# A change to a kernel

A Trainium2 kernel in raw Bass. Each change is traced through the code before it is run; then its result is given, and at the end why.

## The inputs

From the reference program:

~~~python
D_MODEL = 1024
BATCH = 1
SEQ = 256
DEPTH = 2
HEAD_DIM = 64
D_MIX = D_MODEL
CONV_WIDTH = D_MIX // 2
N_CONV_GROUPS = CONV_WIDTH // HEAD_DIM
ATTN_WIDTH = D_MIX - CONV_WIDTH
N_Q_HEADS = ATTN_WIDTH // HEAD_DIM
N_KV_GROUPS = 2
Q_PER_KV = N_Q_HEADS // N_KV_GROUPS
KV_WIDTH = N_KV_GROUPS * HEAD_DIM
N_GATES = 3
CMP_LEN = 32
CMP_STRIDE = 16
CMP_HIDDEN = 256
SLC_LEN = 64
SLC_TOPK = 16
WINDOW = 512
Q_CHUNK = 32
ROPE_THETA = 500000.0
ROPE_DIM = HEAD_DIM // 4
CONV_K = 3
FFN_CONV_K = 3
D_FF = 2816
ALPHA = (2.0 * DEPTH) ** 0.25
BETA = (8.0 * DEPTH) ** -0.25
NEG = -1e30
BIG = 1e9
kernel_name = 'hymba_shortconv_nsa_convffn_deepnorm'
_drawn_inputs = setup_inputs
def setup_inputs(seed: int = 0) -> dict:
    key = jax.random.key(seed)
    ks = jax.random.split(key, 20)
    _, in_cols = _in_split_points()
    nrm = lambda k, shape, s: jax.random.normal(k, shape, jnp.float32) * s
    L = DEPTH
    return {
        'x': nrm(ks[0], (BATCH, SEQ, D_MODEL), 1.0),
        'w_in': nrm(ks[1], (L, D_MODEL, in_cols), D_MODEL ** -0.5),
        'short_conv_w': nrm(ks[2], (L, CONV_K, CONV_WIDTH), CONV_K ** -0.5),
        'cmp_pe': nrm(ks[3], (L, 2, CMP_LEN, HEAD_DIM), 0.02),
        'cmp_w1': nrm(ks[4], (L, 2, CMP_LEN * HEAD_DIM, CMP_HIDDEN), (CMP_LEN * HEAD_DIM) ** -0.5),
        'cmp_b1': nrm(ks[5], (L, 2, CMP_HIDDEN), 0.01),
        'cmp_w2': nrm(ks[6], (L, 2, CMP_HIDDEN, HEAD_DIM), CMP_HIDDEN ** -0.5),
        'cmp_b2': nrm(ks[7], (L, 2, HEAD_DIM), 0.01),
        'head_norm_g': 1.0 + nrm(ks[8], (L, D_MIX), 0.02),
        'w_out': nrm(ks[9], (L, D_MIX, D_MODEL), BETA * D_MIX ** -0.5),
        'ln1_g': 1.0 + nrm(ks[10], (L, D_MODEL), 0.02),
        'ln1_b': nrm(ks[11], (L, D_MODEL), 0.01),
        'w_up': nrm(ks[12], (L, D_MODEL, 2 * D_FF), D_MODEL ** -0.5),
        'ffn_conv_w': nrm(ks[13], (L, FFN_CONV_K, 2 * D_FF), FFN_CONV_K ** -0.5),
        'ffn_conv_b': nrm(ks[14], (L, 2 * D_FF), 0.01),
        'w_down': nrm(ks[15], (L, D_FF, D_MODEL), BETA * D_FF ** -0.5),
        'ln2_g': 1.0 + nrm(ks[16], (L, D_MODEL), 0.02),
        'ln2_b': nrm(ks[17], (L, D_MODEL), 0.01),
    }
def setup_inputs(seed=0):
    import zlib
    import numpy as np
    out = dict(_drawn_inputs(seed))
    spreads = {}
    factors = {'cmp_pe': 6.867,
     'cmp_b1': 8.0,
     'cmp_b2': 7.064,
     'head_norm_g': 5.526,
     'ln1_b': 3.385,
     'ffn_conv_b': 8.0,
     'ln2_b': 3.494}
    for name, (base, spread) in spreads.items():
        noise = np.random.default_rng([zlib.crc32(name.encode()), seed]).standard_normal(out[name].shape)
        drawn = base * np.exp(spread * noise) if base else spread * noise
        out[name] = __import__('jax').numpy.asarray(drawn.astype(out[name].dtype))
    for name, factor in factors.items():
        out[name] = (out[name] * factor).astype(out[name].dtype)
    return out
~~~

## The kernel

This version passes the check below. Parts that the changes do not touch are left out, as marked.

~~~python
from contextlib import ExitStack
import concourse.bass as bass
import numpy as np
from concourse import mybir
P = 128
D_MODEL, SEQ, DEPTH, HEAD = 1024, 256, 2, 64
KT = D_MODEL // P
TT = SEQ // P
CONV_W, ATTN_W, KV_W = 512, 512, 128
NH, NG = ATTN_W // HEAD, 2
NPAIR = NH // NG
ROPE = HEAD // 4
NBLK = SEQ // 16 - 1
# ... lines 14 to 18 left out
SCALE = HEAD ** -0.5
MASKED = -1e30
Q0, KV0, KW0, G0COL = 3 * CONV_W, 3 * CONV_W + ATTN_W, 3 * CONV_W + ATTN_W + 4 * KV_W, 3 * CONV_W + ATTN_W + 6 * KV_W
NGATE = NH * 3
# ... lines 23 to 33 left out
C_ID, C_CM, C_CC, C_SS = 0, 128, 256, 288
C_MA, C_M01, C_BM, C_BLK = 320, 350, 380, 388
C_ALL = C_BLK + 2
def shape_constants():
# ... lines 38 to 41 left out
    half = ROPE // 2
    inv_freq = (500000.0 ** (-(np.arange(half, dtype=np.float32) * 2.0 / ROPE))).astype(np.float32)
# ... lines 44 to 52 left out
    c[:, C_BM:C_BM + NH] = NPAIR * (pos % NG) + pos // NG == np.arange(NH)[None]
    c[:, C_BLK:C_BLK + 2] = (p[:, None] // HEAD == np.arange(2)[None]) / HEAD
    return c
class Chain:
    def __init__(self, eng, sem):
        self.eng, self.sem, self.k = eng, sem, 0
    def mark(self, ins):
        ins.then_inc(self.sem, 1)
        self.k += 1
    def wait(self):
        self.eng.wait_ge(self.sem, self.k)
def att_units():
    out = []
    for t in range(TT):
        for br in range(2):
            n = NPAIR // (t + 1)
            for part in range(t + 1):
                for g in range(NG):
                    out.append((br, t, g, range(part * n, part * n + n), t + 1))
# ... lines 72 to 80 left out
def build(nc, x, w_in, short_conv_w, cmp_pe, cmp_w1, cmp_b1, cmp_w2, cmp_b2, head_norm_g, w_out, ln1_g, ln1_b,
          w_up, ffn_conv_w, ffn_conv_b, w_down, ln2_g, ln2_b, consts, out):
    fp32, f32r, bf16 = mybir.dt.float32, mybir.dt.float32r, mybir.dt.bfloat16
    ALU, ACT, AX = mybir.AluOpType, mybir.ActivationFunctionType, mybir.AxisListType
    with ExitStack() as ctx:
        def sb(name, shape, dt=fp32):
            return ctx.enter_context(nc.sbuf_tensor(name, shape, dt))
        def sem(name):
            return ctx.enter_context(nc.semaphore(name))
# ... lines 90 to 94 left out
        xh, xl = xx[:, :, 0], xx[:, :, 1]
# ... lines 96 to 100 left out
        ident = cst[:, C_ID:C_ID + P]
# ... lines 102 to 104 left out
        neg_half = sb("neg_half", [P, 1])
# ... lines 106 to 114 left out
        qkv = sb("qkv", [P, TT, 20 * HEAD])
        ln_par = qkv[:, :, :].rearrange("p t f -> p (t f)")[:, 0:2 * D_MODEL].rearrange("p (a f) -> p a f", a=2)
        work = sb("work", [P, 2048])
        acc = work[:, 0:1024].rearrange("p (t f) -> p t f", t=TT)
        part = work[:, 1024:2048].rearrange("p (t f) -> p t f", t=TT)
        ffn_y = work[:].rearrange("p (s v c n) -> p s v c n", s=2, v=2, c=2)
        w2 = sb("w2", [P, 2, 2, HEAD])
        b2 = sb("b2", [1, 2, HEAD])
# ... lines 123 to 125 left out
        blocks = [part[:, :, :].rearrange("p t f -> p (t f)")[:, 480 * kv:480 * (kv + 1)]
                  .rearrange("p (j b) -> p j b", j=NJ) for kv in range(2)]
        hid = sb("hid", [P, CMP_HID])
        cprobs = part[:, 1, 0:TT * NH * NBLK]
# ... lines 130 to 133 left out
        hv = sb("hv", [P, 2, NH * NBLK])
        kcTh = sb("kcTh", [P, NG, NBLK], f32r)
        kcTl = sb("kcTl", [P, NG, NBLK], f32r)
        vbd = stage[0:NH * NBLK, :].rearrange("p (h d) -> p h d", h=NH)
# ... lines 138 to 140 left out
        cmax = sb("cmax", [P, TT * NH])
        nmax = sb("nmax", [P, 2, NPAIR])
        rsum = sb("rsum", [P, 3, TT, NH])
        coef = sb("coef", [P, 3, TT, NH])
        mstat = sb("mstat", [P, TT, NH])
        mroot = sb("mroot", [P, TT, NH])
# ... lines 147 to 149 left out
        up_y = conv_o
        conv_sq = sb("conv_sq", [P, 2, SEQ])
        rope_a, rope_b = (conv_sq[:, n, 0:14 * ROPE].rearrange("p (h d) -> p h d", h=14) for n in range(2))
        cstat = sb("cstat", [P, 2, TT, 4])
        croot = sb("croot", [P, 2, TT, 4])
        last_hTh, last_hTl = qTh[:, 0:2, :], qTl[:, 0:2, :]
        conv_mh, conv_ml = hTh, hTl
        blocks_h, blocks_l = ([a[:, kv].rearrange("p c n -> p (c n)")[:, 0:480].rearrange("p (j b) -> p j b", j=NJ)
                               for kv in range(2)] for a in (hTh, hTl))
        stats = sb("stats", [P, TT, 2, 6])
# ... lines 160 to 166 stand in the diff
        raw_in = [sem(f"raw_in{i}") for i in range(RAWS)]
        split_done = [sem(f"split_done{i}") for i in range(RAWS)]
        slot_free = [sem(f"slot_free{i}") for i in range(SLOTS)]
        hi_done = sem("hi_done")
        x_in = [[sem(f"x_in{t}{b}") for b in range(2)] for t in range(TT)]
        ident_in, first_in = sem("ident_in"), sem("first_in")
        first_hi, first_lo = [sem("first_hi0"), sem("first_hi1")], [sem("first_lo0"), sem("first_lo1")]
        const_in, par_in, gate_in = sem("const_in"), sem("par_in"), sem("gate_in")
        ln_in, out_done, stage_free = sem("ln_in"), sem("out_done"), sem("stage_free")
        warm_ready = sem("warm_ready")
# ... lines 177 to 191 left out
        att_ss, att_root, att_ready, mixT_done = sem("att_ss"), sem("att_root"), sem("att_ready"), sem("mixT_done")
        c_copied, z_done, y_init, conv_tapped = sem("c_copied"), sem("z_done"), sem("y_init"), sem("conv_tapped")
        conv_out, sq_done, ms_used = sem("conv_out"), sem("sq_done"), sem("ms_used")
        ms_read, conv_root, bc_done, conv_norm = sem("ms_read"), sem("conv_root"), sem("bc_done"), sem("conv_norm")
        mix_hi, mix_lo, y1_done = sem("mix_hi"), sem("mix_lo"), sem("y1_done")
        ln_stats, ln_root = sem("ln_stats"), sem("ln_root")
        step_par_in, fy_init = sem("step_par_in"), sem("fy_init")
        fy_mid, fy_done = sem("fy_mid"), sem("fy_done")
        up_half, up_low, up_sum = sem("up_half"), sem("up_low"), sem("up_sum")
        rows_done, rows_copied, rows_T = sem("rows_done"), sem("rows_copied"), sem("rows_T")
# ... lines 202 to 208 stand in the diff
            return up_y[:, 2 * v + c, :] if joined(s) else bank[4 + 2 * odd + v][:, SEQ * c:SEQ * (c + 1)]
        def sums_before(L, s):
            return 4 * (L * (STEPS - JOINED) + s - JOINED)
        def xT_turn(L, t, b):
            return 4 * L + (2 * t + b if L else t + 2 * b) + 1
        def out_unit_of(k):
            return U_OUT + (0, 3, 1, 2)[k // 2]
        def mix_turn(L, j, t=0):
            if j < 4:
                return 12 * L + (j + 1 if j < 2 else j + 5)
            return 12 * L + j + (5 if t else -1)
        def raw_round(L, u, i=0):
            return (L * NU + u) // RAWS + 2 * i
        def slot_round(L, u, i=0):
            return (L * NU + u) // SLOTS + i
        def unit_used(eng, L, u, i=0):
            eng.wait_ge(slot_free[slot_of(L, u)], CREDIT + slot_round(L, u, i) + 1)
        def split_hi(act, L, u, i=0):
# ... lines 227 to 229 left out
        def split_lo(eng, L, u, i=0):
# ... lines 231 to 240 left out
        def bcast(ap, axis, shape):
            return ap.unsqueeze(axis).to_broadcast(shape)
        def settled(eng):
            eng.sem_inc(passed, 1)
        block = ctx.enter_context(nc.Block())
        @block.sync
        def _(sp):
            def load(L, u, i, src, **view):
# ... lines 249 to 252 left out
                settled(sp)
# ... lines 254 to 259 left out
            def load_w1(L, kv):
                for half, u in enumerate(W1_U[kv]):
                    src = cmp_w1[bass.ds(L, 1), kv, P * 8 * half:P * 8 * (half + 1), :].rearrange("o (j p) n -> p (o j) n", p=P)
# ... lines 263 to 272 left out
            for L in range(DEPTH):
# ... lines 274 to 276 left out
                if L == 0:
                    for half, landed in enumerate((first_in, raw_in[0])):
                        src = of(w_in, 0)[2 * P * half:2 * P * (half + 1), Q0:Q0 + 512].rearrange("(k p) n -> p k n", p=P)
                        sp.dma_start(raw[0][:, 1024 * half:1024 * (half + 1)].rearrange("p (k n) -> p k n", k=2), src).then_inc(landed, 16)
                        load_x(half, 0)
# ... lines 282 to 326 left out
        def _(act):
            for free in slot_free:
                act.sem_inc(free, CREDIT)
            act.dma_start(ident, consts[:, C_ID:C_ID + P]).then_inc(ident_in, 16)
            act.dma_start(cst[:, P:], consts[:, P:]).then_inc(const_in, 16)
            def first_high(u, half):
                act.wait_ge(first_in if u + half == 0 else raw_in[u], 16)
                cols = slice(1024 * half, 1024 * (half + 1))
                nc.scalar.activation(ring_hi[u][:, cols], raw[u][:, cols], ACT.Copy).then_inc((first_hi[u], hi_done)[half], 1)
            def x_high(L, banks, t, done, hi, halves=(0, 1)):
                for b in halves:
                    act.wait_ge(done, xT_turn(L, t, b) if done is xT_done else 4 * L + 2 * t + b + 1)
                    nc.scalar.activation(xh[:, 4 * b:4 * b + 4, P * t:P * (t + 1)],
# ... lines 340 to 415 left out
                nc.scalar.activation(cprobs, cprobs, ACT.Exp, scale=SCALE).then_inc(cexp_done, 1)
            def copy_cmp(L):
                act.wait_ge(vc_done, 2 * L + 2)
                nc.scalar.activation(acc[:, 1, :], bank[CMP_BANK][:], ACT.Copy).then_inc(vc_copied, 1)
            def mix_high(j, dst, src):
                nc.scalar.activation(dst, src, ACT.Copy, scale=par[:, j:j + 1]).then_inc(mix_hi, 1)
            def mix_conv(L, pair):
                act.wait_ge(conv_norm, 2 * L + pair + 1)
                for m in range(2):
                    mix_high(2 * pair + m, conv_mh[:, pair, m, :], conv_o[:, 2 * pair + m, :])
# ... lines 426 to 432 stand in the diff
            def copy_rows(L, t):
                for v in range(2):
                    if t == 0:
                        act.wait_ge(rows_done, 2 * L + v + 1)
                    else:
                        unit_used(act, L, U_FFN + v)
                    cols = slice(SEQ * v, SEQ * (v + 1))
                    nc.scalar.activation(probs[t][:, cols], bank[ROWS_BANK[t] + v][:, 0:SEQ], ACT.Copy).then_inc(rows_copied, 1)
            def ffn_step(L, s, odd, value, gate, h_user, units, dst=None):
                G = L * STEPS + s
# ... lines 443 to 481 left out
            for L in range(DEPTH):
                if L == 0:
# ... lines 484 to 488 left out
                    for half in range(2):
                        first_high(1, half)
# ... lines 491 to 532 left out
                for g in range(NG):
                    rows = slice(HEAD * g, HEAD * (g + 1))
# ... lines 535 to 574 left out
                for a, w in enumerate((ln1_g, ln1_b)):
                    act.dma_start(ln_par[:, a, :], w[bass.ds(L, 1)].to_broadcast([P, D_MODEL])).then_inc(ln_in, 16)
# ... lines 577 to 583 left out
                for a, w in enumerate((ln2_g, ln2_b)):
                    act.dma_start(ln_par[:, a, :], w[bass.ds(L, 1)].to_broadcast([P, D_MODEL])).then_inc(ln_in, 16)
# ... lines 586 to 592 left out
                    ffn_step(L, 2 * i + 3, 1, (26, i), (27, i), (28, i), [(L, 32, i), (L, 33, i), (L, 34, i)])
                    ffn_step(L, 2 * i + 4, 0, (29, i), (30, i), (31, i), [(L, 35, i), (L, 36, i), (L, 37, i)])
                last = (STEPS - 5) // 2
                following = [(L + 1, u) for u in range(3)] if L + 1 < DEPTH else []
                ffn_step(L, STEPS - 2, 1, (26, last), (27, last), (28, last), [(L, NU - 2), (L, NU - 1)] + following[0:1])
                ffn_step(L, STEPS - 1, 0, (29, last), (30, last), None, (following[1:2] or [None]) + [None] + following[2:3], last_hTh)
        @block.gpsimd
        def _(pool):
            nc.gpsimd.memset(neg_half[:], -0.5).then_inc(const_ready, 1)
            nc.gpsimd.memset(kcTl[:].bitcast(fp32), 0.0).then_inc(const_ready, 1)
# ... lines 603 to 624 stand in the diff
                                      ffn_par[:, bass.ds(s, 1)].rearrange("p o v c k -> p (o v c k)"))\
                    .then_inc(step_par_in, 1)
# ... lines 627 to 637 stand in the diff
                for t in range(TT):
                    deviation(L, 0, t)
                for s in range(3):
                    next_params(L, s, s % 2)
                with pool.Fori(0, (STEPS - 5) // 2) as i:
                    for odd in range(2):
                        next_params(L, 2 * i + 3 + odd, 1 - odd)
                for t in range(TT):
                    deviation(L, 1, t)
        @block.vector
        def _(dve):
# ... lines 649 to 654 left out
            def first_low(u, half):
                if half == 0:
# ... lines 657 to 659 left out
                cols = slice(1024 * half, 1024 * (half + 1))
                V.tensor_tensor(ring_lo[u][:, cols], raw[u][:, cols], ring_hi[u][:, cols].bitcast(fp32),
                                ALU.subtract).then_inc((first_lo[u], split_done[u])[half], 1)
            def masks():
                dve.wait_ge(ident_in, 16)
                V.tensor_copy(ident_b[:], ident).then_inc(masks_ready, 1)
# ... lines 666 to 668 left out
            def x_low(L, banks, t, hi, lo, halves=(0, 1)):
                for b in halves:
                    dve.wait_ge(hi, xT_turn(L, t, b) if hi is xT_hi else 4 * L + 2 * t + b + 1)
                    dst = slice(4 * b, 4 * b + 4), slice(P * t, P * (t + 1))
                    V.tensor_tensor(xl[:, dst[0], dst[1]], bank[banks[t] + b][:].rearrange("p (k n) -> p k n", k=4),
                                    xh[:, dst[0], dst[1]].bitcast(fp32), ALU.subtract).then_inc(lo, 1)
            def rope(L, t, chain):
                dve.wait_ge(qkv_copied, 6 * L + 5 + t)
                head = qkv[:, t, 0:14 * HEAD].rearrange("p (h d) -> p h d", d=HEAD)
# ... lines 678 to 681 left out
                V.tensor_tensor(rope_a, head[:, :, 0:16], cc, ALU.mult)
                V.tensor_tensor(rope_b[:, :, 0:8], head[:, :, 8:16], bcast(ss[:, 0:8], 1, [P, 14, 8]), ALU.mult)
                chain.mark(V.tensor_tensor(rope_b[:, :, 8:16], head[:, :, 0:8], bcast(ss[:, 8:16], 1, [P, 14, 8]), ALU.mult))
                chain.wait()
                V.tensor_tensor(head[:, :, 0:16], rope_a, rope_b, ALU.add).then_inc(rope_done, 1)
            def conv_taps(L, pair, chain):
                dve.wait_ge(y_init, 2 * L + pair + 1)
                for back in (1, 2):
                    if back == 2:
                        chain.wait()
                    for m in range(2):
                        tap = 8 + (2 - back) * 4 + 2 * pair + m
                        ins = V.scalar_tensor_tensor(conv_y[:, m, back:], conv_z[:, m, 0:SEQ - back], par[:, tap:tap + 1],
                                                     conv_y[:, m, back:], ALU.mult, ALU.add)
                    if back == 1:
                        chain.mark(ins)
                    else:
                        ins.then_inc(conv_tapped, 1)
            def conv_product(L, pair):
                dve.wait_ge(conv_tapped, 2 * L + pair + 1)
                unit_used(dve, L, CONV_U[3 * pair + 2])
                V.tensor_tensor(conv_o[:, 2 * pair:2 * pair + 2, :].rearrange("p c n -> p (c n)"),
                                conv_y[:].rearrange("p c n -> p (c n)"), bank[4 + pair][:], ALU.mult).then_inc(conv_out, 1)
            def conv_gate(L, pair):
# ... lines 706 to 708 left out
                V.tensor_tensor(z, z, bank[5][:], ALU.mult).then_inc(z_done, 1)
            def hidden(L, kv, chain):
# ... lines 711 to 713 left out
                for h in range(2):
                    b1 = par[:, 20 + 2 * kv + h:21 + 2 * kv + h]
                    ins = V.tensor_scalar(hx[:, h, :], bank[2 + kv][:, 256 + 32 * h:286 + 32 * h], b1, None, ALU.add)
                chain.mark(ins)
                chain.wait()
                chain.mark(V.tensor_tensor(hu[:], hx[:], hx[:], ALU.mult))
                chain.wait()
                c = float(np.sqrt(2.0 / np.pi))
                chain.mark(V.tensor_scalar(hu[:], hu[:], 0.044715 * c, c, ALU.mult, ALU.add))
                chain.wait()
                V.tensor_tensor(hu[:], hu[:], hx[:], ALU.mult).then_inc(tanh_in, 1)
                dve.wait_ge(tanh_done, 2 * L + kv + 1)
                chain.mark(V.tensor_scalar(ht[:], ht[:], 0.5, 0.5, ALU.mult, ALU.add))
                chain.wait()
                if kv == 0:
                    V.tensor_tensor(hk[:], ht[:], hx[:], ALU.mult).then_inc(hid_ready, 1)
                else:
                    chain.mark(V.tensor_tensor(ht[:], ht[:], hx[:], ALU.mult))
                    chain.wait()
# ... lines 733 to 736 left out
            def maxima(L, n, chain):
# ... lines 738 to 740 left out
                chain.mark(V.tensor_reduce(smax[:, n, 0:nh], bank[n % 2][:].rearrange("p (h k) -> p h k", h=nh), AX.X, ALU.max))
                chain.wait()
                V.tensor_scalar(nmax[:, n % 2, 0:nh], smax[:, n, 0:nh], -SCALE, None, ALU.mult).then_inc(max_done, 1)
# ... lines 744 to 748 left out
            def factors(L, og, chain):
                t, br = og // 2, og % 2
                dve.wait_ge(exp_done, N_ATT * L + O_READY[og])
                chain.wait()
                chain.mark(V.tensor_tensor(coef[:, br, t, :], rsum[:, br, t, :],
                                           egate[:, t, :].rearrange("p (h b) -> p b h", b=3)[:, (br + 1) % 3, :], ALU.mult))
                chain.wait()
                chain.mark(V.reciprocal(coef[:, br, t, :], coef[:, br, t, :]))
            def weigh(L, og, chain):
                t, br = og // 2, og % 2
                dve.wait_ge(pv_done, N_ATT * L + O_READY[og])
                chain.wait()
                dst = part[:, 0, :] if og else acc[:, t, :]
                V.tensor_tensor(dst.rearrange("p (h d) -> p h d", h=NH), bank[2][:].rearrange("p (h d) -> p h d", h=NH),
                                bcast(coef[:, br, t, :], 2, [P, NH, HEAD]), ALU.mult).then_inc(o_read, 1)
            def gather(L, og, chain):
# ... lines 765 to 768 left out
                ins = V.tensor_tensor(acc[:, t, :], acc[:, t, :], part[:, 0, :], ALU.add)
                if og == 3:
                    ins.then_inc(att_summed, 1)
                else:
                    chain.mark(ins)
            def softmax_cmp(L, chain):
                sc = cprobs.rearrange("p (t h c) -> p t h c", t=TT, h=NH)
                scores = bank[CMP_BANK][:, 0:TT * NH * NBLK].rearrange("p (t h c) -> p t h c", t=TT, h=NH)
                dve.wait_ge(cs_done, 2 * L + 2)
                for t in range(TT):
                    ins = V.tensor_tensor(sc[:, t], scores[:, t], bcast(cst[:, C_MA + NBLK * t:C_MA + NBLK * (t + 1)], 1,
                                                                        [P, NH, NBLK]), ALU.add)
                chain.mark(ins)
                chain.wait()
                flat = cprobs.rearrange("p (h c) -> p h c", c=NBLK)
                chain.mark(V.tensor_reduce(cmax[:], flat, AX.X, ALU.max))
                chain.wait()
                V.tensor_tensor(flat, flat, bcast(cmax[:], 2, [P, TT * NH, NBLK]), ALU.subtract).then_inc(cmax_done, 1)
            def scale_cmp(L, chain):
                sc = cprobs.rearrange("p (t h c) -> p t h c", t=TT, h=NH)
                dve.wait_ge(cexp_done, L + 1)
                for t in range(TT):
                    ins = V.tensor_reduce(rsum[:, 2, t].rearrange("p (g i) -> p i g", g=NG),
                                          sc[:, t].rearrange("p (i g) c -> p i g c", g=NG), AX.X, ALU.add)
                chain.mark(ins)
                chain.wait()
                factors_cmp(L, chain)
                for t in range(TT):
                    ins = V.tensor_tensor(sc[:, t].rearrange("p (i g) c -> p i g c", g=NG),
                                          sc[:, t].rearrange("p (i g) c -> p i g c", g=NG),
                                          coef[:, 2, t].rearrange("p (g i) -> p i g", g=NG).unsqueeze(3)
                                          .to_broadcast([P, NPAIR, NG, NBLK]), ALU.mult)
                ins.then_inc(cmp_p, 1)
            def copy_cT(L):
                dve.wait_ge(cT_done, L + 1)
                V.tensor_copy(hid[0:NH * NBLK, :], bank[CMP_BANK][0:NH * NBLK, 0:TT * P]).then_inc(cT_copied, 1)
            def factors_cmp(L, chain):
                c, r = coef[:, 2].rearrange("p t h -> p (t h)"), rsum[:, 2].rearrange("p t h -> p (t h)")
                chain.mark(V.tensor_tensor(coef[:, 2], rsum[:, 2],
                                           egate[:].rearrange("p t (h b) -> p t h b", b=3)[:, :, :, 0], ALU.mult))
                chain.wait()
                chain.mark(V.reciprocal(c, c))
                chain.wait()
                seen = cst[:, C_M01:C_M01 + TT * NBLK].rearrange("p (t c) -> p t c", t=TT)[:, :, 0]
                chain.mark(V.tensor_tensor(coef[:, 2], coef[:, 2], bcast(seen, 2, [P, TT, NH]), ALU.mult))
                chain.wait()
            def add_cmp(L, chain):
# ... lines 816 to 831 stand in the diff
                V.tensor_tensor(half, half, bank[NORM_BANK[pair]][:], ALU.mult).then_inc(conv_norm, 1)
            def mix_low(j, lo, hi, src):
                V.scalar_tensor_tensor(lo, src, par[:, j:j + 1], hi.bitcast(fp32), ALU.mult, ALU.subtract).then_inc(mix_lo, 1)
            def mix_conv_low(L, pair):
                for m in range(2):
                    j = 2 * pair + m
                    dve.wait_ge(mix_hi, mix_turn(L, j))
# ... lines 839 to 847 stand in the diff
                else:
                    unit_used(dve, L, out_unit_of(KT - 1) if which == 0 else NU - 1)
                xt = x_tok[:, t, 512 * n:512 * (n + 1)]
                chain.mark(V.scalar_tensor_tensor(xt, xt, ALPHA, bank[banks[t][n]][:], ALU.mult, ALU.add))
                chain.wait()
                chain.mark(V.bn_stats(stats[:, t, n, :], xt))
            def moments(L, which, t, chain):
                chain.wait()
                settled(dve)
                chain.mark(V.bn_aggr(mv[:, t, :], stats[:, t].rearrange("p n s -> p (n s)")))
                chain.wait()
                V.tensor_scalar(veps[:, t:t + 1], mv[:, t, 1:2], 1e-5, None, ALU.add).then_inc(ln_stats, 1)
            def centre(L, which, t, chain):
                if t == 0:
                    dve.wait_ge(ln_in, 16 * (4 * L + 2 * which + 2))
                for n in range(2):
                    xt, cols = x_tok[:, t, 512 * n:512 * (n + 1)], slice(512 * n, 512 * (n + 1))
                    chain.mark(V.scalar_tensor_tensor(xt, xt, mv[:, t, 0:1], ln_par[:, 0, cols], ALU.subtract, ALU.mult))
            def normalise(L, which, t, ready, chain):
                chain.wait()
                dve.wait_ge(ln_root, 4 * L + 2 * which + t + 1)
                for n in range(2):
                    xt, cols = x_tok[:, t, 512 * n:512 * (n + 1)], slice(512 * n, 512 * (n + 1))
                    V.scalar_tensor_tensor(xt, xt, rstd[:, t:t + 1], ln_par[:, 1, cols], ALU.mult, ALU.add).then_inc(ready, 1)
            def ffn_step(L, s, odd, value, gate, units, hi=None, lo=None):
                G = L * STEPS + s
                def taps(v, back):
# ... lines 875 to 878 left out
                    for c in range(2):
                        ins = V.scalar_tensor_tensor(ffn_y[:, odd, v, c, back:], up_source(s, odd, v, c)[:, 0:SEQ - back],
                                                     step_par[:, odd, v, c, 2 - back:3 - back],
                                                     ffn_y[:, odd, v, c, back:], ALU.mult, ALU.add)
                    ins.then_inc(fy_mid if back == 1 else fy_done, 1)
                if joined(s):
                    for v in range(2):
                        for c in range(2):
                            dve.wait_ge(up_low, sums_before(L, s) + 2 * v + c + 1)
                            y = up_y[:, 2 * v + c, :]
                            V.tensor_tensor(y, y, bank[JOINED_BANK[2 * v + c]][:, 0:SEQ], ALU.add).then_inc(up_sum, 1)
# ... lines 890 to 900 left out
                V.tensor_tensor(y[:, 0], y[:, 0], y[:, 1], ALU.mult).then_inc(h_done, 1)
# ... lines 902 to 911 left out
            chain = Chain(dve, dve_seq)
            for L in range(DEPTH):
                if L == 0:
# ... lines 915 to 919 left out
                    for half in range(2):
                        first_low(1, half)
# ... lines 922 to 943 left out
                for kv in range(2):
                    tok = bank[1][:, 256 * kv:256 * (kv + 1)].rearrange("p (g c r) -> p r g c", g=NG, r=8)
                    for half in range(2):
                        pos = par[:, 24 + 16 * kv + 8 * half:32 + 16 * kv + 8 * half]
                        ins = V.tensor_tensor(blocks[kv][:, 8 * half:8 * half + 8, :].rearrange("p r (g c) -> p r g c", g=NG),
                                              tok[:, :, :, half:half + NBLK],
                                              pos.unsqueeze(2).unsqueeze(3).to_broadcast([P, 8, NG, NBLK]), ALU.add)
# ... lines 951 to 956 left out
                chain.mark(V.tensor_scalar(gates, gates, 1.0, None, ALU.add))
# ... lines 958 to 966 left out
                for g in range(NG):
                    rows = slice(HEAD * g, HEAD * (g + 1))
# ... lines 969 to 977 left out
                V.tensor_tensor(vbd, bcast(bank[3][0:NH * NBLK, 384:384 + HEAD], 1, [NH * NBLK, NH, HEAD]),
                                bcast(cst[0:NH * NBLK, C_BM:C_BM + NH], 2, [NH * NBLK, NH, HEAD]), ALU.mult).then_inc(cmp_copied, 1)
# ... lines 980 to 992 left out
                gather(L, 1, chain)
                scale_cmp(L, chain)
                conv_gate(L, 1)
                normalise_conv(L, 0)
                split_lo(V, L, 15)
                mix_conv_low(L, 0)
                copy_cT(L)
                copy_pT_even(L, 6)
                maxima(L, 8, chain)
# ... lines 1002 to 1008 stand in the diff
                copy_pT_even(L, 8)
                maxima(L, 10, chain)
                weigh(L, 2, chain)
                maxima(L, 11, chain)
                gather(L, 2, chain)
                mix_heads_low(L, 0)
                conv_product(L, 1)
                split_lo(V, L, 17)
                copy_pT_even(L, 10)
                copy_squares(L, 1)
                split_lo(V, L, 18)
                factors(L, 3, chain)
                split_lo(V, L, 19)
                normalise_conv(L, 1)
# ... lines 1023 to 1029 stand in the diff
                mix_heads_low(L, 1)
                residual(L, 0, 0, 1, MIX_BANK, chain)
                moments(L, 0, 0, chain)
                centre(L, 0, 0, chain)
                normalise(L, 0, 0, x1_ready, chain)
                residual(L, 0, 1, 0, MIX_BANK, chain)
                x_low(L, X1T_BANK, 0, x1T_hi, x1T_lo[0])
                residual(L, 0, 1, 1, MIX_BANK, chain)
                moments(L, 0, 1, chain)
                centre(L, 0, 1, chain)
# ... lines 1040 to 1069 left out
        def _(pe):
# ... lines 1071 to 1081 left out
            def transpose_x(L, ready, banks, t, done, halves=(0, 1)):
                for b in halves:
# ... lines 1084 to 1087 left out
                    for k in range(4):
                        ins = pe.transpose(bank[banks[t] + b][:, P * k:P * (k + 1)],
                                           x_tok[:, t, P * (4 * b + k):P * (4 * b + k + 1)], ident)
                    ins.then_inc(done, 1)
            def conv_unit(L, idx, part, half=None):
                u = CONV_U[idx]
                if part == 0 and half in (None, 0):
# ... lines 1095 to 1102 left out
                cols = slice(P * part, P * (part + 1))
                for k in range(KT) if half is None else range(4 * half, 4 * half + 4):
                    ins = mm3(bank[CONV_BANK[idx]][:, SEQ * part:SEQ * (part + 1)], wh[:, k, cols], wl[:, k, cols],
                              xh[:, k, :], xl[:, k, :], k == 0, k == KT - 1)
                if part and half in (None, 1):
                    free_unit(ins, L, u)
            def scores_pair(L, n):
# ... lines 1110 to 1116 left out
                tok = slice(P * t, P * (t + 1))
                for j, h in enumerate(heads):
                    for a, (q, k) in enumerate(((qTh, kTh), (qTh, kTl), (qTl, kTh))):
                        for g in range(NG):
                            rows = slice(HEAD * g, HEAD * (g + 1))
                            pe.matmul(bank[g][:, keys * j:keys * (j + 1)], q[rows, h, tok], k[rows, br, 0:keys],
# ... lines 1123 to 1127 left out
            def transpose_p(L, n):
# ... lines 1129 to 1131 left out
                for m in range(4):
                    ins = pe.transpose(bank[6 + n % 2][:, P * m:P * (m + 1)], probs[n % 2][:, P * m:P * (m + 1)], ident)
                ins.then_inc(pT_done, 1)
            def times_v(L, n):
# ... lines 1136 to 1141 left out
                v0 = (16 if br == 0 else 18) * HEAD + HEAD * g
                for j, h in enumerate(heads):
                    for b in range(kb):
                        ins = pe.matmul(bank[2][:, HEAD * (NPAIR * g + h):HEAD * (NPAIR * g + h + 1)],
                                        probsT[n % 2][:, P * (kb * j + b):P * (kb * j + b + 1)], qkv[:, b, v0:v0 + HEAD],
                                        start=(b == 0), stop=(b == kb - 1))
                ins.then_inc(pv_done, 1)
            def cmp_hidden(L, kv):
                pe.wait_ge(blocks_lo, 2 * L + kv + 1)
                for half, u in enumerate(W1_U[kv]):
                    wait_unit(L, u)
                    wh, wl = w_view(L, u, 8)
                    for j in range(8):
                        k = 8 * half + j
# ... lines 1156 to 1158 left out
            def transpose_hidden(L, kv):
                pe.wait_ge(hid_copied, 2 * L + kv + 1)
                settled(pe)
                for h in range(2):
                    ins = pe.transpose(bank[2 + kv][:, 256 + 32 * h:286 + 32 * h], hid[0:NG * NBLK, P * h:P * (h + 1)],
                                       ident[0:NG * NBLK, 0:NG * NBLK])
                ins.then_inc(hidT_done, 1)
            def cmp_k(L):
                pe.wait_ge(hid_ready, 2 * L + 1)
                for g in range(NG):
                    dst = bank[2][HEAD * g:HEAD * (g + 1), 384:384 + NBLK]
# ... lines 1170 to 1173 left out
            def cmp_v(L):
                pe.wait_ge(hid_ready, 2 * L + 2)
                dst = bank[3][0:NH * NBLK, 384:384 + HEAD]
                for h in range(2):
                    pe.matmul(dst, hv[:, h, :], w2[:, 1, h, :], start=(h == 0), stop=False)
                pe.matmul(dst, ones[0:1, 0:NH * NBLK], b2[0:1, 1, :], start=False, stop=True).then_inc(cmp_done, 1)
            def cmp_scores(L, t):
# ... lines 1181 to 1183 left out
                for h in range(NPAIR):
                    c0 = NG * NBLK * (NPAIR * t + h)
                    tok = slice(P * t, P * (t + 1))
                    ins = mm3(bank[CMP_BANK][:, c0:c0 + NG * NBLK], qTh[:, h, tok], qTl[:, h, tok],
                              *(a[:].rearrange("p g c -> p (g c)") for a in (kcTh, kcTl)), True, True)
                ins.then_inc(cs_done, 1)
            def transpose_cmp(L):
                pe.wait_ge(cmp_p, L + 1)
                for t in range(TT):
                    ins = pe.transpose(bank[CMP_BANK][0:NH * NBLK, P * t:P * (t + 1)],
                                       cprobs[:, NH * NBLK * t:NH * NBLK * (t + 1)], ident)
                ins.then_inc(cT_done, 1)
            def times_v_cmp(L, t):
# ... lines 1197 to 1201 left out
                pe.matmul(bank[CMP_BANK][:], hid[0:NH * NBLK, P * t:P * (t + 1)], vbd.rearrange("p h d -> p (h d)"),
                          start=True, stop=True).then_inc(vc_done, 1)
            def mean_squares(L, pair):
# ... lines 1205 to 1208 left out
                for t in range(TT):
                    for m in range(2):
                        c0 = 4 * t + 2 * m
                        ins = pe.matmul(bank[NORM_BANK[pair]][:, c0:c0 + 2], squares[:, m, P * t:P * (t + 1)],
                                        cst[:, C_BLK:C_BLK + 2], start=True, stop=True)
                ins.then_inc(ms_used, 1)
            def conv_roots(L, pair):
                pe.wait_ge(conv_root, 2 * L + pair + 1)
                for m in range(2):
                    for t in range(TT):
                        for odd in range(2):
                            ins = pe.matmul(bank[NORM_BANK[pair]][HEAD * odd:HEAD * (odd + 1), SEQ * m + P * t:SEQ * m + P * (t + 1)],
                                            croot[:, pair, t, 2 * m + odd:2 * m + odd + 1].to_broadcast([P, HEAD]), ident,
                                            start=True, stop=True)
                ins.then_inc(bc_done, 1)
            def out_product(L, t, c, k):
                unit, tok, cols = out_unit_of(k), slice(P * t, P * (t + 1)), slice(512 * c, 512 * (c + 1))
                if c == 0:
                    if t == 0 and k % 2 == 0:
                        wait_unit(L, unit)
                    pe.wait_ge(mix_lo, mix_turn(L, k, t))
                wh, wl = w_view(L, unit, 2)
                xs = (conv_mh[:, k // 2, k % 2, tok], conv_ml[:, k // 2, k % 2, tok]) if k < 4 else (xh[:, k, tok], xl[:, k, tok])
                ins = mm3(bank[MIX_BANK[t][c]][:], *xs, wh[:, k % 2, cols], wl[:, k % 2, cols],
                          k == OUT_ORDER[t][0], k == OUT_ORDER[t][-1])
                if t and c and k % 2:
                    free_unit(ins, L, unit)
                return ins
            def heads_T(L, t):
                pe.wait_ge(att_ready, 2 * L + t + 1)
# ... lines 1239 to 1245 stand in the diff
            def up_rows(L, t):
                tok = slice(P * t, P * (t + 1))
                for v in range(2):
                    u = U_FFN + v
                    if t == 0:
                        wait_unit(L, u)
                    wh, wl = w_view(L, u, KT)
                    for k in range(KT):
                        if v == 0 and k % 4 == 0:
# ... lines 1255 to 1257 left out
                        ins = mm3(bank[ROWS_BANK[t] + v][:, 0:SEQ], xh[:, k, tok], xl[:, k, tok], wh[:, k, :], wl[:, k, :],
# ... lines 1259 to 1263 left out
            def rows_transposed(L):
                for t in range(TT):
                    for v in range(2):
                        pe.wait_ge(rows_copied, 4 * L + 2 * t + v + 1)
                        for c in range(2):
                            ins = pe.transpose(bank[4 + v][:, SEQ * c + P * t:SEQ * c + P * (t + 1)],
                                               probs[t][:, SEQ * v + P * c:SEQ * v + P * (c + 1)], ident)
                        if t:
                            ins.then_inc(rows_T, 1)
            def up(L, s, odd, value, gate):
                if joined(s):
                    if isinstance(s, int) and s == JOINED:
                        pe.wait_ge(fy_done, FY_CREDIT + 2 * (L * STEPS + s - 1))
                    for v, u in enumerate((value, gate)):
                        wait_unit(L, *u)
                        wh, wl = w_view(L, u[0], KT)
                        for c in range(2):
# ... lines 1281 to 1287 left out
                            for k in range(KT):
                                ins = pe.matmul(dst[:, 0:SEQ], wl[:, k, P * c:P * (c + 1)], xh[:, k, :], start=False,
# ... lines 1290 to 1295 left out
                for v, u in enumerate((value, gate)):
# ... lines 1297 to 1299 left out
                    for part in range(2):
                        for c in range(2):
                            for k in range(4 * part, 4 * part + 4):
                                ins = mm3(bank[4 + 2 * odd + v][:, SEQ * c:SEQ * (c + 1)], wh[:, k, P * c:P * (c + 1)],
                                          wl[:, k, P * c:P * (c + 1)], xh[:, k, :], xl[:, k, :], k == 0 and c == 0, k == KT - 1,
                                          skip_group_check=True)
                    free_unit(ins, L, u[0])
            def down_product(L, s, odd, u, t, n, c):
                wh, wl = w_view(L, u, 2)
                tok, cols = slice(P * t, P * (t + 1)), slice(512 * n, 512 * (n + 1))
                hi, lo = (last_hTh, last_hTl) if s == STEPS - 1 else (hTh[:, odd], hTl[:, odd])
                return mm3(bank[FFN_BANK[t][n]][:], hi[:, c, tok], lo[:, c, tok], wh[:, c, cols], wl[:, c, cols],
# ... lines 1312 to 1350 left out
            for L in range(DEPTH):
# ... lines 1352 to 1356 left out
                for t, first, b in in_order:
                    tok = slice(P * t, P * (t + 1))
# ... lines 1359 to 1367 left out
                    for kk in range(4):
# ... lines 1369 to 1374 left out
                        ins = mm3(bank[first + t][:], xh[:, k, tok], xl[:, k, tok], wh[:, kk, :], wl[:, kk, :],
# ... lines 1376 to 1385 left out
                settled(pe)
                nf = 4 * STEPS
                for k in range(4):
                    pe.transpose(bank[6][:, nf * k:nf * (k + 1)], ffn_stage[:, k, :], ident[0:nf, 0:nf])
                pe.transpose(bank[6][:, 4 * nf:4 * nf + 56], par_stage[:], ident[0:56, 0:56]).then_inc(par_T, 1)
# ... lines 1391 to 1393 left out
                for t in range(TT):
                    tok = slice(P * t, P * (t + 1))
                    for k in range(KT):
                        hi, lo = (wh[:, k, :], wl[:, k, :]) if k < KT - 1 else (kw_last[:, 0, :], kw_last[:, 1, :])
                        ins = mm3(bank[4 + t][:, 0:wide], xh[:, k, tok], xl[:, k, tok], hi, lo, k == 0, k == KT - 1)
# ... lines 1399 to 1402 left out
                for part in range(2):
                    conv_unit(L, 0, part)
                pe.wait_ge(par_ready, L + 1)
                for b in range(2):
                    for t in range(TT):
                        pe.wait_ge(rope_done, 2 * L + t + 1)
                        for m in range(2):
                            h = 2 * b + m
                            ins = pe.transpose(bank[6 + b][:, SEQ * m + P * t:SEQ * m + P * (t + 1)], qkv[:, t, P * h:P * (h + 1)], ident)
                    ins.then_inc(qkT_done, 1)
                for m in range(2):
                    for t in range(TT):
                        col = (10 + 2 * m) * HEAD
                        ins = pe.transpose(bank[0][:, SEQ * m + P * t:SEQ * m + P * (t + 1)], qkv[:, t, col:col + P], ident)
                ins.then_inc(qkT_done, 1)
                for kv in range(2):
                    for g in range(NG):
                        col = (8 + 6 * kv + g) * HEAD
                        for t in range(TT):
                            for odd in range(2):
                                dst = 256 * kv + P * g + 64 * t
                                ins = pe.matmul(bank[1][HEAD * odd:HEAD * (odd + 1), dst:dst + 64], qkv[:, t, col:col + HEAD],
                                                ident[:, odd:P:2], start=True, stop=True)
                ins.then_inc(qkT_done, 1)
                for part in range(2):
                    conv_unit(L, 1, part)
# ... lines 1429 to 1432 left out
                for part in range(2):
                    conv_unit(L, 2, part)
# ... lines 1435 to 1546 left out
~~~

## The check

Each version is built for the chip and then run in the instruction-level simulator with its race detector on. The run must end, and the outputs must be finite and agree with the reference within bounds. A version can fail by a data race, a semaphore race, a deadlock, NaN or inf, wrong values, a read of memory that it has not written, or a refusal by the build. The simulator fills memory that was never written with NaN and refuses most reads of bytes that still belong to an earlier tile.

## Change 1, to the kernel above

~~~diff
--- before.py
+++ after.py
@@ -160,7 +160,7 @@
         mv = sb("mv", [P, TT, 2])
         veps = sb("veps", [P, TT])
         rstd = sb("rstd", [P, TT])
-        CMP_BANK, CONV_BANK, NORM_BANK, HEADS_BANK = 4, (4, 5, 4, 5, 5, 5), (3, 5), (4, 7)
+        CMP_BANK, CONV_BANK, NORM_BANK, HEADS_BANK = 4, (4, 5, 4, 5, 5, 5), (3, 5), ((4, 4), (7, 6))
         XT_BANK, MIX_BANK, X1T_BANK, ROWS_BANK, FFN_BANK = (4, 6), ((3, 4), (0, 1)), (4, 2), (6, 0), ((0, 1), (2, 3))
         JOINED_BANK = (6, 7, 4, 5)
         bank = [ctx.enter_context(nc.psum_tensor(f"bank{i}", [P, 512], fp32)) for i in range(8)]
@@ -202,7 +202,7 @@
         silu_done, h_done, h_hi, h_lo = sem("silu_done"), sem("h_done"), sem("h_hi"), sem("h_lo")
         y2_done = sem("y2_done")
         passed = sem("passed")
-        dve_seq, pool_seq = sem("dve_seq"), sem("pool_seq")
+        dve_seq = sem("dve_seq")
         def joined(s):
             return not isinstance(s, int) or s >= JOINED
         def up_source(s, odd, v, c):
@@ -426,7 +426,7 @@
             def mix_heads(L, t):
                 act.wait_ge(mixT_done, 2 * L + t + 1)
                 for j in range(4):
-                    mix_high(4 + j, xh[:, 4 + j, P * t:P * (t + 1)], bank[HEADS_BANK[t]][:, P * j:P * (j + 1)])
+                    mix_high(4 + j, xh[:, 4 + j, P * t:P * (t + 1)], bank[HEADS_BANK[t][j // 2]][:, P * j:P * (j + 1)])
             def square_heads(L, t):
                 act.wait_ge(att_summed, 2 * L + t + 1)
                 nc.scalar.activation(part[:, t, :], acc[:, t, :], ACT.Square).then_inc(att_sq, 1)
@@ -603,22 +603,19 @@
             nc.gpsimd.memset(ones[:], 1.0).then_inc(const_ready, 1)
             nc.gpsimd.memset(kcTh[:].bitcast(fp32), 0.0).then_inc(const_ready, 1)
             pool.wait_ge(const_ready, 4)
-            def root(chain, var, eps_out, eps, mul, result, half, signal):
-                settled(pool)
-                chain.mark(nc.gpsimd.tensor_scalar(eps_out, var, mul, eps, ALU.mult, ALU.add))
-                chain.wait()
-                nc.gpsimd.tensor_tensor(result, eps_out, half, ALU.pow).then_inc(signal, 1)
             def deviation(L, which, t):
                 pool.wait_ge(ln_stats, 4 * L + 2 * which + t + 1)
                 settled(pool)
                 nc.gpsimd.tensor_tensor(rstd[:, t:t + 1], veps[:, t:t + 1], neg_half[:, 0:1], ALU.pow).then_inc(ln_root, 1)
-            def conv_root_of(L, pair, chain):
+            def conv_root_of(L, pair):
                 pool.wait_ge(ms_read, 2 * L + pair + 1)
-                flat = [a[:, pair].rearrange("p t h -> p (t h)") for a in (cstat, croot)]
-                root(chain, flat[0], flat[0], 1e-6, 1.0, flat[1], neg_half[:].to_broadcast([P, 4 * TT]), conv_root)
-            def heads_root(L, t, chain):
+                settled(pool)
+                var, result = (a[:, pair].rearrange("p t h -> p (t h)") for a in (cstat, croot))
+                nc.gpsimd.tensor_tensor(result, var, neg_half[:].to_broadcast([P, 4 * TT]), ALU.pow).then_inc(conv_root, 1)
+            def heads_root(L, t):
                 pool.wait_ge(att_ss, 2 * L + t + 1)
-                root(chain, mstat[:, t, :], mstat[:, t, :], 1e-6, 1.0 / HEAD, mroot[:, t, :], neg_half[:].to_broadcast([P, NH]), att_root)
+                settled(pool)
+                nc.gpsimd.tensor_tensor(mroot[:, t, :], mstat[:, t, :], neg_half[:].to_broadcast([P, NH]), ALU.pow).then_inc(att_root, 1)
             def step_params(s, odd):
                 settled(pool)
                 nc.gpsimd.tensor_copy(step_par[:, odd].rearrange("p v c k -> p (v c k)"),
@@ -627,11 +624,10 @@
             def next_params(L, s, odd):
                 pool.wait_ge(fy_done, FY_CREDIT + 2 * (L * STEPS + s) + 2)
                 step_params(s + 2, odd)
-            chain = Chain(pool, pool_seq)
             for L in range(DEPTH):
                 for half in range(2):
-                    conv_root_of(L, half, chain)
-                    heads_root(L, half, chain)
+                    conv_root_of(L, half)
+                    heads_root(L, half)
                 pool.wait_ge(par_ready, L + 1)
                 for odd in range(2):
                     step_params(odd, odd)
@@ -816,16 +812,19 @@
                 dve.wait_ge(vc_done, 2 * L + 1)
                 chain.wait()
                 V.tensor_tensor(acc[:, 0, :], acc[:, 0, :], bank[CMP_BANK][:], ALU.add).then_inc(att_summed, 1)
-            def head_squares(L, t):
+            def head_squares(L, t, chain):
                 dve.wait_ge(att_sq, 2 * L + t + 1)
-                V.tensor_reduce(mstat[:, t, :], part[:, t, :].rearrange("p (h d) -> p h d", h=NH), AX.X, ALU.add).then_inc(att_ss, 1)
+                chain.mark(V.tensor_reduce(mstat[:, t, :], part[:, t, :].rearrange("p (h d) -> p h d", h=NH), AX.X, ALU.add))
+                chain.wait()
+                V.tensor_scalar(mstat[:, t, :], mstat[:, t, :], 1.0 / HEAD, 1e-6, ALU.mult, ALU.add).then_inc(att_ss, 1)
             def scale_heads(L, t):
                 dve.wait_ge(att_root, 2 * L + t + 1)
                 a = acc[:, t, :].rearrange("p (h d) -> p h d", h=NH)
                 V.tensor_tensor(a, a, bcast(mroot[:, t, :], 2, [P, NH, HEAD]), ALU.mult).then_inc(att_ready, 1)
             def copy_squares(L, pair):
                 dve.wait_ge(ms_used, 2 * L + pair + 1)
-                V.tensor_copy(cstat[:, pair].rearrange("p t h -> p (t h)"), bank[NORM_BANK[pair]][:, 0:8]).then_inc(ms_read, 1)
+                V.tensor_scalar(cstat[:, pair].rearrange("p t h -> p (t h)"), bank[NORM_BANK[pair]][:, 0:8], 1e-6, None,
+                                ALU.add).then_inc(ms_read, 1)
             def normalise_conv(L, pair):
                 dve.wait_ge(bc_done, 2 * L + pair + 1)
                 half = conv_o[:, 2 * pair:2 * pair + 2, :].rearrange("p c n -> p (c n)")
@@ -839,9 +838,10 @@
                     mix_low(j, conv_ml[:, pair, m, :], conv_mh[:, pair, m, :], conv_o[:, j, :])
             def mix_heads_low(L, t):
                 tok = slice(P * t, P * (t + 1))
-                dve.wait_ge(mix_hi, mix_turn(L, 7, t))
                 for j in range(4):
-                    mix_low(4 + j, xl[:, 4 + j, tok], xh[:, 4 + j, tok], bank[HEADS_BANK[t]][:, P * j:P * (j + 1)])
+                    if j % 2 == 0:
+                        dve.wait_ge(mix_hi, mix_turn(L, 5 + j if t else 7, t))
+                    mix_low(4 + j, xl[:, 4 + j, tok], xh[:, 4 + j, tok], bank[HEADS_BANK[t][j // 2]][:, P * j:P * (j + 1)])
             def residual(L, which, t, n, banks, chain):
                 if t + n < 2:
                     dve.wait_ge(y1_done if which == 0 else y2_done, 2 * L + t + 1)
@@ -1002,7 +1002,7 @@
                 maxima(L, 9, chain)
                 add_cmp(L, chain)
                 conv_taps(L, 1, chain)
-                head_squares(L, 0)
+                head_squares(L, 0, chain)
                 split_lo(V, L, 16)
                 factors(L, 2, chain)
                 scale_heads(L, 0)
@@ -1023,7 +1023,7 @@
                 mix_conv_low(L, 1)
                 weigh(L, 3, chain)
                 gather(L, 3, chain)
-                head_squares(L, 1)
+                head_squares(L, 1, chain)
                 split_lo(V, L, 20)
                 scale_heads(L, 1)
                 residual(L, 0, 0, 0, MIX_BANK, chain)
@@ -1239,7 +1239,7 @@
                 if t == 0:
                     pe.wait_ge(vc_copied, L + 1)
                 for j in range(4):
-                    ins = pe.transpose(bank[HEADS_BANK[t]][:, P * j:P * (j + 1)], acc[:, t, P * j:P * (j + 1)], ident)
+                    ins = pe.transpose(bank[HEADS_BANK[t][j // 2]][:, P * j:P * (j + 1)], acc[:, t, P * j:P * (j + 1)], ident)
                     if t == 0 and j == 0:
                         ins.then_inc(stage_free, 1)
                 ins.then_inc(mixT_done, 1)
~~~

### Trace

1. The hunks in order.
 - `HEADS_BANK` goes from `(4, 7)` to `((4, 4), (7, 6))`. Token tile 1 now uses PSUM bank 7 for j=0,1 and bank 6 for j=2,3.
 - Semaphore `pool_seq` goes.
 - ACT `mix_heads` indexes `HEADS_BANK[t][j // 2]`.
 - GpSimd loses `root` and its chain. `conv_root_of` and `heads_root` become one pow each, on `cstat`/`croot` and `mstat`/`mroot`.
 - DVE `head_squares` gains a chained `tensor_scalar` on `mstat`, and `copy_squares` turns from a copy into an add of 1e-6.
 - `mix_heads_low` waits on `mix_hi` at j=0 and j=2.
 - Two call sites pass `chain`.
 - PE `heads_T` takes the new bank index.

2. Index forms. `HEADS_BANK[t][j // 2]` gives bank 4 four times for t=0, and 7, 7, 6, 6 for t=1. The columns stay `P * j:P * (j + 1)`, so bank 7 holds columns 0:256 and bank 6 holds 256:512. The writer (`heads_T`), the ACT reader and the DVE reader all use the same expression, so every byte read is a byte just transposed. Each transpose stays within one 2 KiB bank.

3. Who held bank 6 before `heads_T(L, 1)`? `transpose_p` writes `bank[6 + n % 2]`. `att_units` gives 4 units for t=0 (n = 4, one part, two groups, two branches) and 8 for t=1, so n runs 0 to 11. The last even one is 10, read by `copy_pT_even(L, 10)` on DVE. `heads_T(L, 1)` begins with `pe.wait_ge(att_ready, 2 * L + 2)`, and `scale_heads(L, 1)` makes that increment. It stands on DVE after `copy_pT_even(L, 10)`, and the Trainium skill (PSUM page) calls the VectorE queue strict FIFO.

4. Does queue order alone carry that read's completion? A data path does too: `times_v` consumes `probsT[0]` written by that copy, then increments `pv_done`, and `weigh(L, 3)` waits for `O_READY[3]` of it before `gather`, `att_summed`, `att_sq`, `head_squares` and `scale_heads`. The exact wait inside `times_v` is in left-out lines 1136 to 1141. The printed chain is already enough to put the copy before `att_ready`.

5. Other users of bank 6 near here: `XT_BANK[1]`, the q/k transposes and `par_T` are at the layer's start. The scores use banks 0 and 1, pv uses 2, norm 3 and 5, the compressed branch 4, the mix 3, 4, 0, 1. None meets bank 6 between unit 10 and the head transposes. The warm-up matmuls are in left-out lines; their bank cannot be read.

6. Who writes bank 6 next? `up_rows(L, 0)` writes `bank[ROWS_BANK[0] + v]`, bank 6 first at v=0, where before only bank 7 (v=1) had held head data. Could it overwrite bank 6 while `mix_heads_low(L, 1)` reads it? The matmuls need `xh` and `xl` of the normalised tokens. Those come from transposes of `x_tok` after `normalise(L, 0, 0, x1_ready, chain)`, which stands after `mix_heads_low(L, 1)` on DVE. `x_low(L, X1T_BANK, 0, ..., x1T_lo[0])` is later still. The exact wait in lines 1255 to 1257 is not printed. The X1T banks are 4, 5 and 2, 3, clear of 6. ACT's bank 6 reads end before `mix_hi` reaches 12L+12, which DVE awaits.

7. The split wait, with numbers. `mix_turn` gives conv j=0..3 → 1, 2, 7, 8; heads t=0 → 3, 4, 5, 6; heads t=1 → 9, 10, 11, 12, each plus 12L. The argument parses as `(5 + j) if t else 7`. For t=1, j=0 waits 12L+10: ACT has finished heads 4 and 5, hence bank 7. DVE then reads bank 7 while ACT may read bank 6: different banks, so no collision. At j=2 it waits 12L+12, after which ACT is done with bank 6. For t=0 both waits are 12L+6, meaning all four bank 4 reads are over before DVE starts. In layer 1 the values are 22, 24 and 18.

8. Are those thresholds unambiguous? `mix_hi` is incremented by one per ACT activation, on a FIFO engine, so the tenth increment is head 5 and no other engine can meet the wait. `mix_lo` increments keep their order, so PE's `mix_turn(L, k, t)` waits mean the same products.

9. `xh[:, 4..5, tok]` is read by DVE as `hi` at 12L+10, and ACT is then writing `xh[:, 6..7, tok]`: disjoint slices. `xl[:, 4.., tok]` is written a little earlier than before. Could an earlier PE reader of `xl` for tile 1, such as `conv_unit`, still be running? Conv pair 1 has been consumed by `mix_hi` 12L+8, which precedes 12L+9 and needs all conv products. That closes it.

10. `head_squares`. The reduce is marked, `chain.wait()` holds until `dve_seq` reaches the new k, then the in-place `tensor_scalar` reads `mstat` and increments `att_ss`. The same-engine read-after-write is covered by a real semaphore, which the skill's VectorE page demands. The value is sum/64 + 1e-6, as Pool formerly computed. `chain` exists in the DVE block before the loop, and L is a Python integer, so the added marks shift later totals consistently. Does a device loop use the chain? The printed part of DVE `ffn_step` uses `fy_mid`, `fy_done` and `h_done`; its remaining lines are not printed.

11. `copy_squares`. One PSUM input of 8 columns, one immediate, fp32 SBUF output: legal on VectorE. `C_BLK` already carries 1/HEAD, so adding 1e-6 equals the old `mul` 1.0 plus eps. Bank 3 or 5 is read once, before `ms_read`, as with the copy.

12. Pool. `conv_root_of` waits `ms_read`, then reads `cstat` with eps inside; `heads_root` waits `att_ss`, which now fires after the scaled write. Both operands are SBUF. The removed Pool writes took only `pool_seq` waits with them, and each result still raises `conv_root` or `att_root`. `settled(pool)` is still issued once per call. In the next layer, can DVE overwrite `cstat` or `mstat` while Pool reads? DVE waited `att_root` in `scale_heads` for the one. For the other it waited `bc_done`, behind PE's `conv_root`, in `normalise_conv`.

13. `part[:, 0, :]` is rewritten by `weigh(L, 2)`. The reduce that reads it has finished by the chain wait, so this is tighter than before. `stage_free` still fires at t=0, j=0. No printed user of `pool_seq` remains.

14. Weighing: no fault was found. The riskiest new access is the write and double read of bank 6 for head columns 256:512. It is closed in front by `pe.wait_ge(att_ready, 2 * L + t + 1)` and behind by `normalise(L, 0, 0, x1_ready, chain)` standing after `mix_heads_low(L, 1)`. Doubt remains only for unprinted uses of bank 6. The forecast is a pass.

Verdict before the run: it passes the check (chance of passing: 88 in 100).

### Result

The version passed the check. It also gave the right result on a Trainium2 chip.

## Why change 1 passed

A near version failed with a data race:

~~~text
PsumBankConflict: PSUM bank conflict (core 0): DVE READ(bank4) and the earlier Activation READ(bank4) both use PSUM bank 4, partitions 0-31, and nothing orders them: the earlier instruction is Activation instruction #103 and engine DVE is only synchronized with Activation instructions through #100.
Prior Instruction I-621 : ACT Activation out=[dt.float32r@xx_set+3584:[[4096, 128], [1, 128]]] in=[dt.float32@bank4_set+384:[[512, 128], [1, 128]], 0, dt.float32@par_set+7:[[56, 128], [1, 1]], 0] func=ActivationFunctionType.Copy  update:S[mix_hi]++1
[cut]
~~~

From that version to this one:

~~~diff
--- before.py
+++ after.py
@@ -161,5 +161,5 @@
         veps = sb("veps", [P, TT])
         rstd = sb("rstd", [P, TT])
-        CMP_BANK, CONV_BANK, NORM_BANK, HEADS_BANK = 4, (4, 5, 4, 5, 5, 5), (3, 5), (4, 7)
+        CMP_BANK, CONV_BANK, NORM_BANK, HEADS_BANK = 4, (4, 5, 4, 5, 5, 5), (3, 5), ((4, 4), (7, 6))
         XT_BANK, MIX_BANK, X1T_BANK, ROWS_BANK, FFN_BANK = (4, 6), ((3, 4), (0, 1)), (4, 2), (6, 0), ((0, 1), (2, 3))
         JOINED_BANK = (6, 7, 4, 5)
@@ -427,5 +427,5 @@
                 act.wait_ge(mixT_done, 2 * L + t + 1)
                 for j in range(4):
-                    mix_high(4 + j, xh[:, 4 + j, P * t:P * (t + 1)], bank[HEADS_BANK[t]][:, P * j:P * (j + 1)])
+                    mix_high(4 + j, xh[:, 4 + j, P * t:P * (t + 1)], bank[HEADS_BANK[t][j // 2]][:, P * j:P * (j + 1)])
             def square_heads(L, t):
                 act.wait_ge(att_summed, 2 * L + t + 1)
@@ -840,6 +840,7 @@
                 tok = slice(P * t, P * (t + 1))
                 for j in range(4):
-                    dve.wait_ge(mix_hi, mix_turn(L, 4 + j, t))
-                    mix_low(4 + j, xl[:, 4 + j, tok], xh[:, 4 + j, tok], bank[HEADS_BANK[t]][:, P * j:P * (j + 1)])
+                    if j % 2 == 0:
+                        dve.wait_ge(mix_hi, mix_turn(L, 5 + j if t else 7, t))
+                    mix_low(4 + j, xl[:, 4 + j, tok], xh[:, 4 + j, tok], bank[HEADS_BANK[t][j // 2]][:, P * j:P * (j + 1)])
             def residual(L, which, t, n, banks, chain):
                 if t + n < 2:
@@ -1239,5 +1240,5 @@
                     pe.wait_ge(vc_copied, L + 1)
                 for j in range(4):
-                    ins = pe.transpose(bank[HEADS_BANK[t]][:, P * j:P * (j + 1)], acc[:, t, P * j:P * (j + 1)], ident)
+                    ins = pe.transpose(bank[HEADS_BANK[t][j // 2]][:, P * j:P * (j + 1)], acc[:, t, P * j:P * (j + 1)], ident)
                     if t == 0 and j == 0:
                         ins.then_inc(stage_free, 1)
~~~

The easiest break is DVE and ACT reading one PSUM bank together. The PSUM page states the deciding rule: two engines on one bank and 32-partition quadrant at once collide, read against read included. The message reports such a pair.

The near version waited per head, `dve.wait_ge(mix_hi, mix_turn(L, 4 + j, t))`. With `HEADS_BANK` at `(4, 7)`, all four heads of t=0 sat in bank 4. The prior instruction reads `bank4_set+384` with scale `par_set+7`, which is the last head, j=7 of `par`. DVE was synchronised only through Activation #100, and #103 is three later. That fits the first low read, released after the first head's high part.

In this version `mix_turn(L, 5 + j if t else 7, t)` makes t=0 wait for 12L+6, when all four ACT reads of bank 4 have finished. For t=1 the first wait is 12L+10, so ACT has left bank 7 and can only be in bank 6. The second is 12L+12, after ACT's last read of bank 6. The split `((4, 4), (7, 6))` is what makes the earlier wait for t=1 sound. In the near version all of t=1 shared bank 7 with the same per-head waits; the message does not name that pair, so a conflict there is likely but not run.

The trace in hindsight. The forecast was right. Step 7 decided it: thresholds 6 for t=0 and 10 and 12 for t=1, each plus 12L, recount correctly, as do 22, 24 and 18 for layer 1. The units n = 0 to 11 and the bank columns also recount. Step 14 ranked bank 6's new user as the riskiest access, while the near run points to the DVE and ACT sharing that step 7 had closed. Steps 4, 5, 6 and 10 leaned on left-out lines: the wait in `times_v`, the warm-up bank, the waits of `up_rows` and the rest of `ffn_step`. The pass settles in the simulator that none of these breaks the run, and the chip run gave the right result.

To carry over. When a wait between two readers of PSUM is made finer, map each threshold to the bank that the other engine may still be reading, because disjoint columns of one bank and quadrant still conflict. An earlier release is sound only where the remaining accesses lie in another bank or quadrant.
